# A change to a kernel

A Trainium2 kernel in raw Bass. Each change is traced through the code before it is run; then its result is given, and at the end why.

## The inputs

From the reference program:

~~~python
D_MODEL = 1024
BATCH = 1
SEQ = 512
DEPTH = 1
MIX_WIDTH = D_MODEL
DA_HEADS = 4
DA_QK_DIM = 64
DA_V_DIM = 2 * DA_QK_DIM
DA_WIDTH = DA_HEADS * DA_V_DIM
RET_HEADS = 4
RET_QK_DIM = 64
RET_V_DIM = 2 * RET_QK_DIM
RET_WIDTH = RET_HEADS * RET_V_DIM
Q_BLOCK = 128
RET_CHUNK = 128
EPS = 1e-6
DA_Q_COLS = DA_HEADS * 2 * DA_QK_DIM
DA_K_COLS = DA_HEADS * 2 * DA_QK_DIM
DA_V_COLS = DA_WIDTH
DA_G_COLS = DA_WIDTH
RET_Q_COLS = RET_HEADS * RET_QK_DIM
RET_K_COLS = RET_HEADS * RET_QK_DIM
RET_V_COLS = RET_WIDTH
RET_G_COLS = RET_WIDTH
IN_WIDTH = DA_Q_COLS + DA_K_COLS + DA_V_COLS + DA_G_COLS + RET_Q_COLS + RET_K_COLS + RET_V_COLS + RET_G_COLS
CONV_WIDTH = D_MODEL
CONV_K = 3
N_Q_HEADS = 16
N_KV_HEADS = 4
HEAD_DIM = 64
ATTN_WIDTH = N_Q_HEADS * HEAD_DIM
KV_WIDTH = N_KV_HEADS * HEAD_DIM
WINDOW = 128
BLOCK = 128
N_BRANCHES = 2
NEG_INF = -1e30
IN_COLS = sum(IN_SIZES)
SPLIT_POINTS = tuple(int(c) for c in np.cumsum(IN_SIZES)[:-1])
_drawn_inputs = setup_inputs
def setup_inputs(seed=0):
    out = dict(first_inputs(seed))
    for name, value in second_inputs(seed + 1).items():
        if name != "x":
            out[name + "_2"] = value
    return out
def setup_inputs(seed=0):
    import zlib
    import numpy as np
    out = dict(_drawn_inputs(seed))
    spreads = {}
    factors = {'norm_w': 3.102,
     'q_norm_w': 8.0,
     'k_norm_w': 8.0,
     'lambda_q1': 64.0,
     'lambda_q2': 3.71,
     'lambda_k2': 5.695,
     'subln_w': 8.0,
     'q_norm_g_2': 39.417,
     'k_norm_g_2': 33.595,
     'sinks_2': 64.0,
     'gate_b_2': 64.0,
     'norm_g_2': 3.589}
    for name, (base, spread) in spreads.items():
        noise = np.random.default_rng([zlib.crc32(name.encode()), seed]).standard_normal(out[name].shape)
        drawn = base * np.exp(spread * noise) if base else spread * noise
        out[name] = __import__('jax').numpy.asarray(drawn.astype(out[name].dtype))
    for name, factor in factors.items():
        out[name] = (out[name] * factor).astype(out[name].dtype)
    return out
~~~

## The kernel

This version passes the check below. Parts that the changes do not touch are left out, as marked.

~~~python
from contextlib import ExitStack
import concourse.bass as bass
from concourse import mybir
F32 = mybir.dt.float32
F32R = mybir.dt.float32r
I32 = mybir.dt.int32
ALU = mybir.AluOpType
ACT = mybir.ActivationFunctionType
AXX = mybir.AxisListType.X
P = 128
S = 512
ST = S // P
D = 1024
KC = D // P
EPS = 1e-6
LAMBDA_INIT = 0.8 - 0.6
HD = 64
QK_SCALE = HD ** -0.5
DA_HEADS = 4
RET_HEADS = 4
KV_HEADS = 4
GROUP = 4
TAB = (2 * ST - 1) * P
CENTRE = (ST - 1) * P
BIG = 1e30
R_GATE = 3 * KC
R_KW = R_GATE + 2 * KC
ROWS = R_KW + 5
SLOTS = 4
SPLIT_AHEAD = 2
RSQRT_SEED = 0x5F3759DF
NAT, TRA = "natural", "transposed"
(U_K, U_Q, U_V, U_RQK, U_RV, U_GA, U_GR, U_O0, U_O1, U_KV, U_Q20, U_Q21, U_Z0, U_Z1) = range(14)
U_CONV = 14
U_GATE_A = U_CONV + KC
U_GATE_B = U_GATE_A + KC // 2
U_OUT = U_GATE_B + KC // 2
UNITS = U_OUT + 2
PIECES = 4 * UNITS
# ... lines 40 to 58 left out
UNIT = [unit_columns(u) for u in range(UNITS)]
NATURAL_BEFORE = [sum(UNIT[v][0] == NAT for v in range(u)) for u in range(UNITS)]
DA_STEPS = DA_HEADS * ST
WIN_STEPS = ST * KV_HEADS
DA_FIRST = 4 * U_RQK
RET_FIRST = DA_STEPS + 6
WIN_FIRST = 4 * U_Z0 + 5
XS_HOOKS = (9, 10, 11, 12, 13, 14, 20, 21)
TURNS = [("KT", U_Q, 0), ("QT", U_V, 0), ("KT2", U_Q20, 0), ("QT2", U_Q21, 0), ("QT2", U_Z0, 4)]
def steps_after(n, half):
    out = []
    i = 2 * n + half
    if 0 <= i < 4:
        out.append(("XT", 4 + i))
    i = 2 * (n - 4 * U_O1 - 1) + half
    if 0 <= i < 4:
        out.append(("XT", KC + i))
    i = 2 * (n - 4 * U_KV) + half - 1
    if 0 <= i < 4:
        out.append(("XT", KC + 4 + i))
    for b, unit in enumerate((U_K, U_KV)):
        i = 2 * (n - 4 * unit) + half
        if i == 4:
            out.append(("RS_X", b))
        if i == 6:
            out.append(("RS_ROW", b))
    if (n, half) == (2, 1):
        out.append(("ROWS", 0))
    i = 2 * (n - 4 * U_GA) + half
    if 2 <= i < 2 + 2 * KC and i % 2 == 0:
        out.append(("GATE", i // 2 - 1))
    for kind, unit, first in TURNS:
        j = 2 * (n - 4 * unit) + half - (4 if kind == "QT" else 3)
        if 0 <= j < 4:
            out.append((kind, first + j))
    i = 2 * (n - 4 * U_KV) + half
    if i in XS_HOOKS:
        out.append(("XS", XS_HOOKS.index(i)))
    if (n, half) == (3, 0):
        out.append(("DECAYS", 0))
    g = 2 * (n - DA_FIRST) + half
    if 3 <= g < DA_STEPS + 3:
        out.append(("AV", g - 3))
    if 2 <= g < DA_STEPS + 2:
        out.append(("TW", g - 2))
    if 0 <= g < DA_STEPS:
        out.append(("S", g))
# ... lines 106 to 117 left out
    h, odd = divmod(g - RET_FIRST, 2)
    if not odd:
        if 0 <= h < RET_HEADS:
            out += [("KV", h), ("RS", h)]
        if 1 <= h < RET_HEADS + 1:
            out.append(("RA", h - 1))
    finals = {20: 0, 21: 1, 23: 2, 25: 3, 27: 4, 29: 5, 31: 6, 34: 7}
    if g in finals:
        out.append(("F", finals[g]))
    if odd and 1 <= h < RET_HEADS + 1:
        out.append(("RB", h - 1))
    k, phase = divmod(2 * (n - WIN_FIRST) + half, 3)
    if phase == 0:
# ... lines 131 to 145 left out
def tiles_wait(n, half):
    k, phase = divmod(2 * (n - WIN_FIRST) + half, 3)
    return half == 1 and 0 <= k < WIN_STEPS + 2 and phase in (0, 1)
STEPS = {(n, half): steps_after(n, half) for n in range(PIECES) for half in range(2)}
BANK_T_USERS = ("KT", "QT", "TW", "F", "KT2", "QT2", "TP")
T_USE = {}
# ... lines 152 to 156 left out
def tiles_done(n, half):
    u, q = divmod(n, 4)
    if UNIT[u][0] == TRA:
        return [(u, q)] if half == 1 else []
    return [(u, 2 * half), (u, 2 * half + 1)] if q == 3 else []
def build(nc, a):
    with ExitStack() as ctx:
        def sb(name, shape, dt=F32, stack=ctx):
            return stack.enter_context(nc.sbuf_tensor(name, shape, dt))
        def sem(name):
            return ctx.enter_context(nc.semaphore(name))
# ... lines 168 to 174 left out
        ident = sb("ident", [P, P])
        mask = sb("mask", [P, 2 * P])
        own = sb("own", [P, P])
        cols = sb("cols", [P, ROWS])
        norm_cols = sb("norm_cols", [P, 2 * KC])
        qws = sb("qws", [P, 1]); q2ws = sb("q2ws", [P, 1]); sub_s = sb("sub_s", [P, 1])
        lam_s = sb("lam_s", [P, 2]); lam_e = sb("lam_e", [P, 2]); neg_lam = sb("neg_lam", [P, 1])
        lam_j = sb("lam_j", [P, HD])
        dec = sb("dec", [P, 8]); dec_a = sb("dec_a", [P, 8]); dec_e = sb("dec_e", [P, 8])
# ... lines 184 to 198 left out
        kw, qw, k2w, q2w, sub_w = (cols[:, r:r + 1] for r in range(R_KW, ROWS))
        start = ExitStack()
        x_in = sb("x_in", [P, ST, D], stack=start)
        sq_x = sb("sq_x", [P, ST, D], stack=start)
        norm_rows = sb("norm_rows", [2 * KC, P], stack=start)
        rows = sb("rows", [ROWS, P], stack=start); lam_v = sb("lam_v", [P, 4, HD], stack=start)
# ... lines 205 to 216 left out
        prob = sb("prob", [P, 2, 2, S], stack=one)
# ... lines 218 to 221 left out
        sq = sb("sq", [P, S], stack=one)
# ... lines 223 to 236 left out
        stage = prob[:].rearrange("p a b s -> p (a b) s")
# ... lines 238 to 270 left out
        def q2(h):
            if h < 8:
                return q2_stack[:, h, :].rearrange("p (s q) -> p s q", s=ST)
            return (yc_hi if h < 12 else yc_lo)[:, 2:2 + ST, (h % 4) * P:(h % 4 + 1) * P]
        def halves(c):
            return (slice(0, HD), slice(HD, P))[::1 - 2 * c]
        stage2 = prob2[:].rearrange("p a b s -> p (a b s)").rearrange("p (t s) -> p t s", t=4)
        proj = ctx.enter_context(nc.psum_tensor("proj", [P, SLOTS, S], F32))
        score = ctx.enter_context(nc.psum_tensor("score", [P, 2, S], F32))
        bank_t = ctx.enter_context(nc.psum_tensor("bank_t", [P, S], F32))
        bank_o = ctx.enter_context(nc.psum_tensor("bank_o", [P, S], F32))
        def o2_heads(rows_, odd):
            return bank_o[rows_, :].rearrange("p (c odd q) -> p c odd q", c=2, odd=2)[:, :, odd, :]
        x_landed = [sem(f"x_landed{s}") for s in range(ST)]
# ... lines 285 to 287 left out
        rows_turned = sem("rows_turned")
        raw_landed = [sem(f"raw_landed{i}") for i in range(SLOTS)]
        hi_done = sem("hi_done")
        w_split = sem("w_split")
        piece_done = sem("piece_done")
        natural_done = sem("natural_done")
        evacuated = [sem(f"evacuated{b}") for b in range(SLOTS)]
        xt_done = sem("xt_done")
        xt_hi_done = sem("xt_hi_done")
        xt_split = sem("xt_split")
# ... lines 298 to 300 left out
        rs_done = sem("rs_done")
        diag_done = sem("diag_done"); rs_turned = sem("rs_turned"); rs_row_done = sem("rs_row_done")
        xt_scaled = sem("xt_scaled")
        dec_abs = sem("dec_abs"); dec_exp = sem("dec_exp")
        lam_sum = sem("lam_sum"); lam_exp = sem("lam_exp")
        weights_ready = sem("weights_ready")
# ... lines 307 to 333 left out
        def wait_tile(eng, u, j):
            if UNIT[u][0] == NAT and j < 3:
                eng.wait_ge(natural_done, 3 * NATURAL_BEFORE[u] + j + 1)
            else:
                eng.wait_ge(piece_done, 4 * u + j + 1)
        def wait_evacuated(eng, u, j):
            eng.wait_ge(evacuated[j], u + 1)
        def bank(u, j):
            return proj[:, j, :]
        turn_banks = [bank_t, bank_o]
        xt_banks = [score[:, 0, :], score[:, 1, :], bank_o[:], bank_t[:]]
        N_PARAMS = 18
        block = ctx.enter_context(nc.Block())
        @block.sync
        def _(sp):
            def load_piece(n):
                u, q = divmod(n, 4)
                kind, cols = UNIT[u]
                if kind == NAT:
                    w, c = cols[0]
                    src = a[w][0, 256 * q:256 * q + 256, c:c + 512].rearrange("(k p) c -> p k c", p=P)
                    dst = w_raw[:, n % SLOTS, :].rearrange("p (k c) -> p k c", k=2)
                else:
                    w, c = cols[q]
                    src = a[w][0, :, c:c + P].rearrange("(k p) c -> p k c", p=P)
                    dst = w_raw[:, n % SLOTS, :].rearrange("p (k c) -> p k c", k=KC)
                sp.dma_start(dst, src).then_inc(raw_landed[n % SLOTS], 16)
            for s in range(ST):
                sp.dma_start(x_in[:, s, :], a["x"][0, s * P:(s + 1) * P, :]).then_inc(x_landed[s], 16)
                if s == 1:
                    load_piece(0)
            def load_parameters():
                sp.dma_start(rows[0:R_GATE, :], a["conv_w_2"][0].rearrange("k (t p) -> (k t) p", p=P)).then_inc(params, 16)
                sp.dma_start(rows[R_GATE:R_KW, :], a["gate_b_2"].rearrange("o (t p) -> (o t) p", p=P)).then_inc(params, 16)
                for i, w in enumerate(("k_norm_w", "q_norm_w", "k_norm_g_2", "q_norm_g_2")):
                    for h in range(2):
                        sp.dma_start(rows[R_KW + i:R_KW + i + 1, h * HD:(h + 1) * HD], a[w]).then_inc(params, 16)
                sp.dma_start(rows[ROWS - 1:ROWS, :], a["subln_w"]).then_inc(params, 16)
                for i, w in enumerate(("lambda_q1", "lambda_q2", "lambda_k1", "lambda_k2")):
                    sp.dma_start(lam_v[:, i, :], a[w][0, :].partition_broadcast(P)).then_inc(params, 16)
                for i, w in enumerate(("ret_decay_fwd", "ret_decay_bwd")):
                    sp.dma_start(dec[:, 4 * i:4 * i + 4], a[w][0, :].partition_broadcast(P)).then_inc(params, 16)
                sp.dma_start(sink[:], a["sinks_2"][0, :].partition_broadcast(P)).then_inc(params, 16)
            for n in range(1, PIECES):
                if n == SLOTS:
                    load_parameters()
                if n >= SLOTS:
                    sp.wait_ge(piece_done, n - SLOTS + 1)
                load_piece(n)
            for h in range(2):
                for s in range(ST):
                    wait_evacuated(sp, U_OUT + h, s)
                    sp.dma_start(a["out"][0, s * P:(s + 1) * P, h * 512:(h + 1) * 512],
                                 x1[:, s, h * 512:(h + 1) * 512]).then_inc(out_written, 16)
            sp.wait_ge(out_written, 16 * 2 * ST)
        @block.gpsimd
        def _(pool):
            pool.memset(ident[:], 0.0).then_inc(pool_chain, 1)
            pool.wait_ge(pool_chain, 1)
            pool.affine_select(out=ident[:], in_=ident[:], compare_op=ALU.not_equal, fill=1.0, base=0,
                               pattern=[[-1, P]], channel_multiplier=1).then_inc(setup, 1)
            pool.iota(table[:, 0, :].bitcast(I32), pattern=[[1, TAB]], base=-CENTRE, channel_multiplier=-1).then_inc(setup, 1)
            pool.memset(mask[:], 0.0).then_inc(pool_chain, 1)
            pool.wait_ge(pool_chain, 2)
            pool.affine_select(out=mask[:], in_=mask[:], compare_op=ALU.is_ge, fill=BIG, base=P,
                               pattern=[[-1, 2 * P]], channel_multiplier=1).then_inc(pool_chain, 1)
            pool.wait_ge(pool_chain, 3)
            pool.affine_select(out=mask[:], in_=mask[:], compare_op=ALU.is_ge, fill=BIG, base=-1,
                               pattern=[[1, 2 * P]], channel_multiplier=-1).then_inc(pool_chain, 1)
            pool.memset(own[:], 1.0).then_inc(pool_chain, 1)
            pool.wait_ge(pool_chain, 5)
            pool.affine_select(out=own[:], in_=own[:], compare_op=ALU.is_ge, fill=0.0, base=0,
                               pattern=[[1, P]], channel_multiplier=-1).then_inc(setup_mask, 1)
            for n in range(PIECES):
                slot = n % SLOTS
                pool.wait_ge(raw_landed[slot], 16 * (n // SLOTS) + 16)
                if n >= SLOTS:
                    pool.wait_ge(piece_done, n - SLOTS + 1)
                pool.tensor_scalar(w_hi[:, slot, :], w_raw[:, slot, :], 1.0, 1.0, ALU.mult, ALU.mult).then_inc(hi_done, 1)
        @block.scalar
        def _(act):
# ... lines 415 to 417 left out
            def done(ins):
                chain[0] += 1
                ins.then_inc(act_chain, 1)
                act.wait_ge(act_chain, chain[0])
            def take_xt(m):
                b, c = divmod(m, KC)
                act.wait_ge(xt_done, m + 1)
                if m == KC + 4:
                    act.wait_ge(ssq_done, 3 * ST)
                act.activation(x_raw[b][0][:, c, :], xt_banks[c % 4], ACT.Copy, scale=norm_cols[:, m:m + 1]).then_inc(xt_hi_done, 1)
            def row_squares(s):
                act.wait_ge(x_landed[s], 16)
                act.activation(sq_x[:, s, :], x_in[:, s, :], ACT.Square, accum_out=ssq[:, s:s + 1]).then_inc(ssq_done, 1)
            row_squares(0)
            row_squares(1)
            act.wait_ge(norms_ready, 1)
            for c in range(4):
                take_xt(c)
            row_squares(2)
            row_squares(3)
            squares = [0]
            def square(dst, src):
                if squares[0]:
                    act.wait_ge(sq_used, squares[0])
                act.activation(dst, src, ACT.Square).then_inc(sq_done, 1)
                squares[0] += 1
            def distance_table(h):
                act.activation(table[:, h % 2, :], diff[:], ACT.Abs, scale=2.0 ** (-8.0 * (h + 1) / DA_HEADS)).then_inc(distance_done, 1)
            last_tanh = ()
            def take_low(m):
                act.wait_ge(av2_done, m + 1)
                if m:
                    act.wait_ge(o2_gated, m)
                for odd in range(2):
                    act.activation(o2_sum[odd * HD:(odd + 1) * HD, :, :], o2_heads(slice(HD, P), odd), ACT.Copy).then_inc(o2_low, 1)
            def take_retention(m):
                act.wait_ge(rt_done, m + 1)
                if m == 6:
                    act.wait_ge(av_done, DA_STEPS)
                dst = rkT[:, m, :] if m < 2 else q_decT[:, m - 2, :] if m < 6 else rqT[:, m - 6, :]
                act.activation(dst, score[:, m % 2, :], ACT.Copy).then_inc(rt_free, 1)
            for n in range(PIECES):
                for half in range(2):
# ... lines 461 to 463 left out
                    for u, j in tiles_done(n, half):
# ... lines 465 to 468 left out
                        wait_tile(act, u, j)
                        b = bank(u, j)
                        if u in (U_K, U_Q):
                            if u == U_Q:
                                act.wait_ge(heads_done, ST)
                            act.wait_ge(rs_done, 1)
                            act.activation(stage[:, j, :], b, ACT.Copy, scale=rs_x[:, 0, j:j + 1]).then_inc(evacuated[j], 1)
                            if u == U_K:
                                wait_evacuated(act, u, j)
                                square(sq[:], stage[:, j, :])
                        elif u == U_V:
                            act.wait_ge(t_done, T_USE[("KT", 3)] + 1)
                            act.activation(va[:, j, :], b, ACT.Copy, scale=rs_x[:, 0, j:j + 1]).then_inc(evacuated[j], 1)
                        elif u == U_RQK:
                            act.wait_ge(t_done, T_USE[("KT", 3)] + 1)
                            act.activation(rqk[:, j, 0:256], b[:, 0:256], ACT.Copy, scale=rs_x[:, 0, j:j + 1])
# ... lines 485 to 524 left out
                            last_tanh = (u, j)
                            if u < U_GATE_A:
                                act.activation(th2[:], b, ACT.Tanh, scale=0.5).then_inc(th_done, 1)
                            else:
                                t = 2 * ((u - U_GATE_A) % (KC // 2)) + j // 2 + (KC if u >= U_GATE_B else 0)
                                act.activation(th2[:], b, ACT.Tanh, bias=half_b[:, t:t + 1], scale=0.5).then_inc(evacuated[j], 1)
                    if (n, half) == (4 * U_Q + 3, 1):
                        for j in range(ST):
                            wait_evacuated(act, U_Q, j)
                            square(sq[:], stage[:, j, :])
                    for kind, m in STEPS[(n, half)]:
                        if kind == "XT":
                            take_xt(m)
                        elif kind == "RS_ROW":
                            act.wait_ge(rs_turned, m + 1)
                            act.activation(rs_row[m], bank_o[:], ACT.Copy).then_inc(rs_row_done, 1)
                        elif kind == "ROWS":
                            act.wait_ge(dec_abs, 1)
                            act.activation(dec_e[:], dec_a[:], ACT.Exp, scale=-1.0).then_inc(dec_exp, 1)
                            act.wait_ge(lam_sum, 1)
                            act.activation(lam_e[:], lam_s[:], ACT.Exp).then_inc(lam_exp, 1)
                        elif kind == "KT":
                            if m == 0:
                                act.wait_ge(weights_ready, 1)
                            act.wait_ge(t_done, T_USE[(kind, m)] + 1)
                            for mp in range(2):
# ... lines 551 to 554 left out
                        elif kind == "QT":
                            act.wait_ge(t_done, T_USE[(kind, m)] + 1)
                            for mp in range(2):
                                here, _ = halves(mp)
                                act.activation(q_stack[here, 2 * m + mp, :], bank_t[here, :], ACT.Copy, scale=qws[here, :]).then_inc(qk_hi_done, 1)
                        elif kind == "TW":
                            act.wait_ge(t_done, T_USE[(kind, m)] + 1)
                            if m >= 2:
                                act.wait_ge(av_done, m - 1)
                            act.activation(wT[:, m % 2, :], bank_t[:], ACT.Copy).then_inc(t_free, 1)
                        elif kind == "S":
                            act.wait_ge(neg_max, m + 1)
# ... lines 567 to 587 left out
                        elif kind == "KT2":
                            act.wait_ge(t_done, T_USE[(kind, m)] + 1)
                            act.activation(k2_hi[:, m, :], bank_t[:], ACT.Copy, scale=k2w).then_inc(qk2_hi_done, 1)
                        elif kind == "QT2":
                            act.wait_ge(t_done, T_USE[(kind, m)] + 1)
# ... lines 593 to 611 left out
                        elif kind == "TP":
                            tiles = 1 if m < KV_HEADS else 2
                            act.wait_ge(pT_done, m + 1)
                            if m:
                                act.wait_ge(av2_done, m)
                            act.activation(pT_hi[:, 0:tiles, :, :], pT[:, 0:tiles, :, :], ACT.Copy).then_inc(pT_hi_done, 1)
                    if (n, half) == (4 * U_V, 0):
                        act.wait_ge(diff_done, 1)
                        act.wait_ge(rs_turned, 1)
                        distance_table(0)
                        distance_table(1)
                    if (n, half) == (4 * U_RQK, 0):
                        act.wait_ge(decay_arg, 1)
# ... lines 625 to 630 left out
        def _(dve):
            chain = [0]
            def done(ins):
                chain[0] += 1
                ins.then_inc(dve_chain, 1)
                dve.wait_ge(dve_chain, chain[0])
            def rsqrt(n, width):
                v, y, t = rs_v[:, 0:n], rs_y[:, 0:n], rs_t[:, 0:n]
                done(dve.tensor_scalar(v, v, 1.0 / width, EPS, ALU.mult, ALU.add))
                done(dve.tensor_scalar(t.bitcast(I32), v.bitcast(I32), 1, None, ALU.logical_shift_right))
                done(dve.tensor_scalar(y.bitcast(I32), t.bitcast(I32), -1.0, float(RSQRT_SEED), ALU.mult, ALU.add))
                for _ in range(3):
                    done(dve.scalar_tensor_tensor(out=t, in0=y, scalar=-0.5, in1=y, op0=ALU.mult, op1=ALU.mult))
                    done(dve.tensor_tensor(t, t, v, ALU.mult))
                    done(dve.scalar_tensor_tensor(out=y, in0=t, scalar=1.5, in1=y, op0=ALU.add, op1=ALU.mult))
            def take_xt_low(m):
                b, c = divmod(m, KC)
                dve.wait_ge(xt_hi_done, m + 1)
                dve.scalar_tensor_tensor(out=x_raw[b][1][:, c, :], in0=xt_banks[c % 4], scalar=norm_cols[:, m:m + 1],
                                         in1=x_raw[b][0][:, c, :].bitcast(F32), op0=ALU.mult, op1=ALU.subtract).then_inc(xt_split, 1)
            def split_piece(n):
                slot = n % SLOTS
                dve.wait_ge(hi_done, n + 1)
                dve.tensor_tensor(w_lo[:, slot, :], w_raw[:, slot, :], w_hi[:, slot, :].bitcast(F32),
                                  ALU.subtract).then_inc(w_split, 1)
            dve.wait_ge(norms_turned, 1)
            dve.tensor_copy(norm_cols[:], bank_t[:, 0:2 * KC]).then_inc(norms_ready, 1)
            dve.wait_ge(norms_ready, 1)
            split_piece(0)
            for c in range(4):
                take_xt_low(c)
            split_piece(1)
            def prepare_parameters():
                dve.wait_ge(params, 16 * N_PARAMS)
                done(dve.tensor_scalar(dec_a[:], dec[:], -1.0, None, ALU.mult))
                dve.tensor_tensor(dec_a[:], dec_a[:], dec[:], ALU.max).then_inc(dec_abs, 1)
                dve.wait_ge(rows_turned, 1)
                done(dve.tensor_copy(cols[:], bank_t[:, 0:ROWS]))
                done(dve.tensor_tensor_reduce(lam_j[:], lam_v[:, 0, :], lam_v[:, 2, :], 1.0, 0.0, ALU.mult, ALU.add, lam_s[:, 0:1]))
                dve.tensor_tensor_reduce(lam_j[:], lam_v[:, 1, :], lam_v[:, 3, :], 1.0, 0.0, ALU.mult, ALU.add,
                                         lam_s[:, 1:2]).then_inc(lam_sum, 1)
                dve.tensor_scalar(q2ws[:], q2w, QK_SCALE, None, ALU.mult)
                dve.tensor_scalar(sub_s[:], sub_w, 1.0 - LAMBDA_INIT, 0.5, ALU.mult, ALU.mult)
                dve.tensor_scalar(neg_sink[:], sink[:], -1.0, None, ALU.mult)
                dve.tensor_scalar(half_b[:], gate_b, 0.5, None, ALU.mult)
                dve.tensor_scalar(qws[:], qw, QK_SCALE, None, ALU.mult).then_inc(weights_ready, 1)
                dve.wait_ge(dec_exp, 1)
                done(dve.tensor_scalar(dec_z[:], dec_e[:], 2.0, None, ALU.add))
                done(dve.reciprocal(dec_z[:], dec_z[:]))
                done(dve.tensor_tensor(dec_z[:], dec_z[:], dec_e[:], ALU.mult))
                done(dve.tensor_tensor(dec_q[:], dec_z[:], dec_z[:], ALU.mult))
                done(dve.tensor_scalar(dec_p[:], dec_q[:], 1.0 / 17, None, ALU.mult))
                for k in range(15, 2, -2):
                    done(dve.scalar_tensor_tensor(out=dec_p[:], in0=dec_p[:], scalar=1.0 / k, in1=dec_q[:], op0=ALU.add, op1=ALU.mult))
                done(dve.scalar_tensor_tensor(out=dec_p[:], in0=dec_p[:], scalar=1.0, in1=dec_z[:], op0=ALU.add, op1=ALU.mult))
                done(dve.tensor_scalar(dec_p[:], dec_p[:], 2.0, None, ALU.mult))
                done(dve.scalar_tensor_tensor(out=log_g[:], in0=dec[:], scalar=0.0, in1=dec_p[:], op0=ALU.min, op1=ALU.subtract))
                done(dve.tensor_scalar(neg_log_b[:], log_g[:, 4:8], -1.0, None, ALU.mult))
                dve.wait_ge(lam_exp, 1)
                done(dve.scalar_tensor_tensor(out=neg_lam[:], in0=lam_e[:, 1:2], scalar=LAMBDA_INIT, in1=lam_e[:, 0:1],
                                              op0=ALU.subtract, op1=ALU.subtract))
                dve.wait_ge(setup, 2)
                dve.tensor_copy(diff[:], table[:, 0, :].bitcast(I32)).then_inc(diff_done, 1)
            def prepare_decays():
                dve.wait_ge(diff_done, 1)
                minus_p = diff[:, CENTRE:CENTRE + 1]
                for k, (sign, steps) in enumerate(((-1.0, 1.0), (1.0, P), (1.0, P - 1.0), (-1.0, 0.0))):
                    dve.tensor_scalar(steps_to[:, k:k + 1], minus_p, sign, float(steps), ALU.mult, ALU.add).then_inc(dve_chain, 1)
                    chain[0] += 1
                dve.wait_ge(dve_chain, chain[0])
                for k in range(4):
                    dve.tensor_scalar(ret_c[:, k, :], log_g[:, 4 * (k % 2):4 * (k % 2) + 4], steps_to[:, k:k + 1], None, ALU.mult)
                dve.tensor_scalar(ret_c[:, 4:6, :], log_g[:].rearrange("p (c h) -> p c h", c=2), float(P), None, ALU.mult)
                near = diff[:, CENTRE:CENTRE + P]
                for h in range(RET_HEADS):
                    done(dve.tensor_scalar(dmat[:, h, :], near, neg_log_b[:, h:h + 1], None, ALU.mult))
                    last = dve.scalar_tensor_tensor(out=dmat[:, h, :], in0=near, scalar=log_g[:, h:h + 1], in1=dmat[:, h, :],
                                                    op0=ALU.mult, op1=ALU.min)
                last.then_inc(decay_arg, 1)
            sums = [0]
            def head_sums(dst, buf, heads):
                sums[0] += 1
                dve.wait_ge(sq_done, sums[0])
                dve.tensor_reduce(dst, buf.rearrange("p (h d) -> p h d", h=heads), AXX, ALU.add).then_inc(sq_used, 1)
# ... lines 715 to 803 left out
            def take_steps(n, half):
                for kind, m in STEPS[(n, half)]:
                    if kind == "XT":
                        take_xt_low(m)
                    elif kind == "RS_X":
# ... lines 809 to 814 left out
                        if m == 0:
                            dve.tensor_scalar(rs_k[:], rs_y[:, 0:ST], QK_SCALE, None, ALU.mult)
                        dve.tensor_copy(rs_x[:, m, :], rs_y[:, 0:ST]).then_inc(rs_done, 1)
                        dve.memset(ones[m], 1.0)
                        dve.tensor_tensor(diag[m].rearrange("p (s r) -> p s r", s=ST), ident[:].unsqueeze(1).broadcast_to([P, ST, P]),
                                          rs_y[:, 0:ST].unsqueeze(2).broadcast_to([P, ST, P]), ALU.mult).then_inc(diag_done, 1)
                        dve.wait_ge(diag_done, m + 1)
                    elif kind == "ROWS":
                        prepare_parameters()
                    elif kind == "DECAYS":
                        prepare_decays()
                    elif kind in ("KT", "QT"):
                        for mp in range(2):
                            here, there = halves(mp)
                            dve.wait_ge(qk_hi_done, 2 * T_USE[(kind, m)] + mp + 1)
                            dst, high, scale = (k_lo2, k_hi2, kw) if kind == "KT" else (q_stack, q_stack, qws)
                            b = turn_banks[m % 2 if kind == "KT" else 0]
                            for r in ((here, there) if kind == "KT" else (there,)):
# ... lines 833 to 859 left out
                    elif kind == "S":
# ... lines 861 to 867 left out
                        for mp in range(2):
                            dve.tensor_tensor_reduce(prob[:, sl, mp, :], score[:, mp, :], table[:, h % 2, CENTRE - i * P:CENTRE - i * P + S],
                                                     1.0, -3e38, ALU.subtract, ALU.max, mx[:, sl, mp:mp + 1]).then_inc(score_read, 1)
                        dve.wait_ge(score_read, 2 * m + 2)
                        dve.tensor_scalar(neg_mx[:, sl, :], mx[:, sl, :], -1.0, None, ALU.mult).then_inc(neg_max, 1)
                    elif kind == "W":
                        sl = m % 2
# ... lines 875 to 981 left out
                    elif kind == "AG":
# ... lines 983 to 985 left out
                        for odd in range(2):
                            r = slice(odd * HD, (odd + 1) * HD)
                            dve.wait_ge(o2_low, 2 * m + odd + 1)
                            dve.tensor_tensor(o2_sum[r, :, :], o2_heads(slice(0, HD), odd), o2_sum[r, :, :], ALU.add).then_inc(o2_summed, 1)
                        dve.wait_ge(o2_summed, 2 * m + 2)
                        g2 = gT2[:, 2 * j:2 * j + 2, i * P:(i + 1) * P]
                        dve.scalar_tensor_tensor(out=g2, in0=o2_sum[:], scalar=0.5, in1=g2, op0=ALU.mult, op1=ALU.mult).then_inc(o2_gated, 1)
                    elif kind == "OS":
                        dve.wait_ge(o2_gated, WIN_STEPS)
                        done(dve.tensor_copy(o2_hi[:, m, :], gT2[:, m, :]))
                        dve.tensor_tensor(o2_lo[:, m, :], gT2[:, m, :], o2_hi[:, m, :].bitcast(F32), ALU.subtract).then_inc(o2_split, 1)
            for n in range(PIECES):
                if n + SPLIT_AHEAD < PIECES:
                    split_piece(n + SPLIT_AHEAD)
                for half in range(2):
                    if n < WIN_FIRST:
                        take_tiles(n, half)
                    take_steps(n, half)
                    if half == 0 and tiles_wait(n - 1, 1):
                        take_tiles(n - 1, 1)
                    if n >= WIN_FIRST and not tiles_wait(n, half):
                        take_tiles(n, half)
        @block.tensor
        def _(pe):
            def products(out, left, right, first, last):
                pe.matmul(out, left[0], right[0], start=first, stop=False)
                pe.matmul(out, left[0], right[1], start=False, stop=False)
                return pe.matmul(out, left[1], right[0], start=False, stop=last)
            def transposes(step, sources, outs):
                if step[0] == "TP" and step[1]:
                    pe.wait_ge(pT_done, step[1])
                elif step[0] == "KT":
                    if step[1] >= 2:
                        pe.wait_ge(t_free, T_USE[step] - 1)
                elif T_USE[step]:
                    pe.wait_ge(t_free, T_USE[step])
                for src, dst in zip(sources, outs):
                    last = pe.transpose(dst, src, ident[:])
                last.then_inc(t_done, 1)
            def quarters(t):
                return [t[:, c * P:(c + 1) * P] for c in range(4)]
            def step(kind, m):
                if kind == "XT":
                    b, c = divmod(m, KC)
                    if b:
                        for s in range(ST):
                            wait_evacuated(pe, U_O0 + c // 4, s)
                    if c >= 4:
                        pe.wait_ge(xt_split, m - 3)
                    for src, dst in zip([x_rows[b][:, s, c * P:(c + 1) * P] for s in range(ST)], quarters(xt_banks[c % 4])):
                        last = pe.transpose(dst, src, ident[:])
                    last.then_inc(xt_done, 1)
                elif kind == "RS_ROW":
                    pe.wait_ge(diag_done, m + 1)
                    pe.wait_ge(xt_split, KC * m + KC - 1)
                    pe.matmul(bank_o[:], ones[m], diag[m], start=True, stop=True).then_inc(rs_turned, 1)
                elif kind == "ROWS":
                    pe.wait_ge(params, 16 * N_PARAMS)
                    pe.wait_ge(xt_split, KC)
                    pe.transpose(bank_t[:, 0:ROWS], rows[:], ident[0:ROWS, 0:ROWS]).then_inc(rows_turned, 1)
                elif kind in ("KT", "QT"):
                    pe.wait_ge(heads_done, ST if kind == "KT" else 2 * ST)
                    src = k_heads if kind == "KT" else stage
                    transposes((kind, m), [src[:, s, m * P:(m + 1) * P] for s in range(ST)], quarters(turn_banks[m % 2 if kind == "KT" else 0]))
                elif kind == "S":
                    h, i = divmod(m, ST)
# ... lines 1052 to 1063 left out
                elif kind == "AV":
                    h, i = divmod(m, ST)
                    pe.wait_ge(t_free, T_USE[("TW", m)] + 1)
                    if m == 0:
                        for j in range(ST):
                            wait_evacuated(pe, U_V, j)
                    if i == 0 and h:
                        pe.wait_ge(o_free, h)
# ... lines 1072 to 1146 left out
                elif kind == "AV2":
# ... lines 1148 to 1156 left out
                    for c in range(tiles):
                        v_parts = v2[:, i - c, j, :, :].rearrange("p c d -> p (c d)")
                        pe.matmul(bank_o[:], v_parts, pT_hi[:, c, :, :].rearrange("p r q -> p (r q)"), start=c == 0, stop=False)
                        last = pe.matmul(bank_o[:], v_parts, pT_lo[:, c, :, :].rearrange("p r q -> p (r q)"), start=False, stop=c == tiles - 1)
                    last.then_inc(av2_done, 1)
            pe.wait_ge(setup, 1)
            pe.wait_ge(norms_landed, 32)
            pe.transpose(bank_t[:, 0:2 * KC], norm_rows[:], ident[0:2 * KC, 0:2 * KC]).then_inc(norms_turned, 1)
            pe.wait_ge(norms_ready, 1)
            for s in range(ST):
                pe.wait_ge(x_landed[s], 16)
                for c in range(4):
                    last = pe.transpose(xt_banks[c][:, s * P:(s + 1) * P], x_in[:, s, c * P:(c + 1) * P], ident[:])
                    if s == ST - 1:
                        last.then_inc(xt_done, 1)
            for n in range(PIECES):
                u, q = divmod(n, 4)
                slot = n % SLOTS
                if u in (U_KV, U_Q20, U_Q21):
                    left = x_raw[1]
                elif u in (U_O0, U_O1):
                    left = (mix_hi, mix_lo)
                elif u >= U_OUT:
                    left = (yc_hi, yc_lo)
                else:
                    left = (xt_hi, xt_lo)
                if UNIT[u][0] == NAT:
                    w = [t[:, slot, :].rearrange("p (k c) -> p k c", k=2) for t in (w_hi, w_lo)]
                    order = [(kk, s) for kk in range(2) for s in range(ST)] if q < 3 else [(kk, s) for s in range(ST) for kk in range(2)]
                    for e, (kk, s) in enumerate(order):
                        if q == 0 and kk == 0 and u:
                            pe.wait_ge(evacuated[s], u)
                        if u in (U_K, U_KV) and (s == 0 or q == 3):
                            pe.wait_ge(xt_split, (KC if u == U_KV else 0) + 2 * q + kk + 1)
                        if u == U_O0 and (s == 0 or q == 3):
                            pe.wait_ge(mixed, 2 * q + kk + 1)
                        if u == U_OUT and (s == 0 or q == 3):
                            pe.wait_ge(merged, 2 * q + kk + 1)
                        if e == 0:
                            pe.wait_ge(w_split, n + 1)
                        k = 2 * q + kk
                        last = products(bank(u, s), [t[:, k, s * P:(s + 1) * P] for t in left], [t[:, kk, :] for t in w],
                                        k == 0, k == KC - 1)
                        if e == 7:
                            last.then_inc(piece_done, 1)
                        elif q == 3 and kk == 1:
                            last.then_inc(natural_done, 1)
# ... lines 1204 to 1206 left out
                else:
# ... lines 1208 to 1217 left out
                    pe.wait_ge(evacuated[q], u)
                    pe.wait_ge(w_split, n + 1)
                    for k in range(KC):
                        last = products(bank(u, q), [t[:, k, :] for t in w], [t[:, k, :] for t in right], k == 0, k == KC - 1)
                        if k == KC - 1:
                            last.then_inc(piece_done, 1)
                        if k % 4 == 3:
                            for kind, m in STEPS[(n, k // 4)]:
                                step(kind, m)
_INS = ["x", "norm_w", "w_in", "q_norm_w", "k_norm_w", "lambda_q1", "lambda_k1", "lambda_q2", "lambda_k2", "subln_w",
        "ret_decay_fwd", "ret_decay_bwd", "w_out", "norm_g_2", "w_in_2", "conv_w_2", "q_norm_g_2", "k_norm_g_2",
        "sinks_2", "w_conv_out_2", "w_attn_out_2", "gate_b_2", "w_out_2"]
def kernel(**inputs):
# ... lines 1231 to 1236 left out
    for name in _INS:
        v = _np.ascontiguousarray(inputs[name])
        arrays[f"in_{name}_dram"] = v
        args[name] = nc.dram_tensor(f"in_{name}_dram", v.shape, _mybir.dt.from_np(v.dtype), kind="ExternalInput").ap()
    args["out"] = nc.dram_tensor("out_0_dram", (1, S, D), _mybir.dt.float32, kind="ExternalOutput").ap()
# ... lines 1242 to 1245 left out
~~~

## The check

Each version is built for the chip and then run in the instruction-level simulator with its race detector on. The run must end, and the outputs must be finite and agree with the reference within bounds. A version can fail by a data race, a semaphore race, a deadlock, NaN or inf, wrong values, a read of memory that it has not written, or a refusal by the build. The simulator fills memory that was never written with NaN and refuses most reads of bytes that still belong to an earlier tile.

## Change 1, to the kernel above

~~~diff
--- before.py
+++ after.py
@@ -27,7 +27,7 @@
 R_KW = R_GATE + 2 * KC
 ROWS = R_KW + 5
 SLOTS = 4
-SPLIT_AHEAD = 2
+SPLIT_AHEAD = 3
 RSQRT_SEED = 0x5F3759DF
 NAT, TRA = "natural", "transposed"
 (U_K, U_Q, U_V, U_RQK, U_RV, U_GA, U_GR, U_O0, U_O1, U_KV, U_Q20, U_Q21, U_Z0, U_Z1) = range(14)
@@ -68,8 +68,8 @@
 def steps_after(n, half):
     out = []
     i = 2 * n + half
-    if 0 <= i < 4:
-        out.append(("XT", 4 + i))
+    if 0 <= i < 6:
+        out.append(("XT", 2 + i))
     i = 2 * (n - 4 * U_O1 - 1) + half
     if 0 <= i < 4:
         out.append(("XT", KC + i))
@@ -84,6 +84,8 @@
             out.append(("RS_ROW", b))
     if (n, half) == (2, 1):
         out.append(("ROWS", 0))
+    if (n, half) == (4 * U_V, 1):
+        out.append(("PARAMS", 0))
     i = 2 * (n - 4 * U_GA) + half
     if 2 <= i < 2 + 2 * KC and i % 2 == 0:
         out.append(("GATE", i // 2 - 1))
@@ -94,7 +96,7 @@
     i = 2 * (n - 4 * U_KV) + half
     if i in XS_HOOKS:
         out.append(("XS", XS_HOOKS.index(i)))
-    if (n, half) == (3, 0):
+    if (n, half) == (4 * U_V + 2, 1):
         out.append(("DECAYS", 0))
     g = 2 * (n - DA_FIRST) + half
     if 3 <= g < DA_STEPS + 3:
@@ -121,7 +123,7 @@
             out += [("KV", h), ("RS", h)]
         if 1 <= h < RET_HEADS + 1:
             out.append(("RA", h - 1))
-    finals = {20: 0, 21: 1, 23: 2, 25: 3, 27: 4, 29: 5, 31: 6, 34: 7}
+    finals = {21: 0, 22: 1, 23: 2, 25: 3, 27: 4, 29: 5, 33: 6, 35: 7}
     if g in finals:
         out.append(("F", finals[g]))
     if odd and 1 <= h < RET_HEADS + 1:
@@ -358,10 +360,10 @@
                     src = a[w][0, :, c:c + P].rearrange("(k p) c -> p k c", p=P)
                     dst = w_raw[:, n % SLOTS, :].rearrange("p (k c) -> p k c", k=KC)
                 sp.dma_start(dst, src).then_inc(raw_landed[n % SLOTS], 16)
-            for s in range(ST):
-                sp.dma_start(x_in[:, s, :], a["x"][0, s * P:(s + 1) * P, :]).then_inc(x_landed[s], 16)
-                if s == 1:
-                    load_piece(0)
+            for i in range(4):
+                cols_i = slice(256 * i, 256 * i + 256)
+                sp.dma_start(x_in[:, :, cols_i], a["x"][0, :, cols_i].rearrange("(s p) c -> p s c", p=P)).then_inc(x_landed[i], 16)
+                load_piece(i)
             def load_parameters():
                 sp.dma_start(rows[0:R_GATE, :], a["conv_w_2"][0].rearrange("k (t p) -> (k t) p", p=P)).then_inc(params, 16)
                 sp.dma_start(rows[R_GATE:R_KW, :], a["gate_b_2"].rearrange("o (t p) -> (o t) p", p=P)).then_inc(params, 16)
@@ -374,11 +376,9 @@
                 for i, w in enumerate(("ret_decay_fwd", "ret_decay_bwd")):
                     sp.dma_start(dec[:, 4 * i:4 * i + 4], a[w][0, :].partition_broadcast(P)).then_inc(params, 16)
                 sp.dma_start(sink[:], a["sinks_2"][0, :].partition_broadcast(P)).then_inc(params, 16)
-            for n in range(1, PIECES):
-                if n == SLOTS:
-                    load_parameters()
-                if n >= SLOTS:
-                    sp.wait_ge(piece_done, n - SLOTS + 1)
+            load_parameters()
+            for n in range(SLOTS, PIECES):
+                sp.wait_ge(piece_done, n - SLOTS + 1)
                 load_piece(n)
             for h in range(2):
                 for s in range(ST):
@@ -426,15 +426,12 @@
                     act.wait_ge(ssq_done, 3 * ST)
                 act.activation(x_raw[b][0][:, c, :], xt_banks[c % 4], ACT.Copy, scale=norm_cols[:, m:m + 1]).then_inc(xt_hi_done, 1)
             def row_squares(s):
-                act.wait_ge(x_landed[s], 16)
+                for i in range(4):
+                    act.wait_ge(x_landed[i], 16)
                 act.activation(sq_x[:, s, :], x_in[:, s, :], ACT.Square, accum_out=ssq[:, s:s + 1]).then_inc(ssq_done, 1)
-            row_squares(0)
-            row_squares(1)
             act.wait_ge(norms_ready, 1)
-            for c in range(4):
-                take_xt(c)
-            row_squares(2)
-            row_squares(3)
+            take_xt(0)
+            take_xt(1)
             squares = [0]
             def square(dst, src):
                 if squares[0]:
@@ -473,9 +470,6 @@
                                 act.wait_ge(heads_done, ST)
                             act.wait_ge(rs_done, 1)
                             act.activation(stage[:, j, :], b, ACT.Copy, scale=rs_x[:, 0, j:j + 1]).then_inc(evacuated[j], 1)
-                            if u == U_K:
-                                wait_evacuated(act, u, j)
-                                square(sq[:], stage[:, j, :])
                         elif u == U_V:
                             act.wait_ge(t_done, T_USE[("KT", 3)] + 1)
                             act.activation(va[:, j, :], b, ACT.Copy, scale=rs_x[:, 0, j:j + 1]).then_inc(evacuated[j], 1)
@@ -528,6 +522,10 @@
                             else:
                                 t = 2 * ((u - U_GATE_A) % (KC // 2)) + j // 2 + (KC if u >= U_GATE_B else 0)
                                 act.activation(th2[:], b, ACT.Tanh, bias=half_b[:, t:t + 1], scale=0.5).then_inc(evacuated[j], 1)
+                    if n == 4 * U_K + 3:
+                        for j in (2 * half, 2 * half + 1):
+                            wait_evacuated(act, U_K, j)
+                            square(sq[:], stage[:, j, :])
                     if (n, half) == (4 * U_Q + 3, 1):
                         for j in range(ST):
                             wait_evacuated(act, U_Q, j)
@@ -535,10 +533,13 @@
                     for kind, m in STEPS[(n, half)]:
                         if kind == "XT":
                             take_xt(m)
+                            if m in (4, 5):
+                                row_squares(2 * m - 8)
+                                row_squares(2 * m - 7)
                         elif kind == "RS_ROW":
                             act.wait_ge(rs_turned, m + 1)
                             act.activation(rs_row[m], bank_o[:], ACT.Copy).then_inc(rs_row_done, 1)
-                        elif kind == "ROWS":
+                        elif kind == "PARAMS":
                             act.wait_ge(dec_abs, 1)
                             act.activation(dec_e[:], dec_a[:], ACT.Exp, scale=-1.0).then_inc(dec_exp, 1)
                             act.wait_ge(lam_sum, 1)
@@ -615,7 +616,7 @@
                             if m:
                                 act.wait_ge(av2_done, m)
                             act.activation(pT_hi[:, 0:tiles, :, :], pT[:, 0:tiles, :, :], ACT.Copy).then_inc(pT_hi_done, 1)
-                    if (n, half) == (4 * U_V, 0):
+                    if (n, half) == (4 * U_V + 3, 0):
                         act.wait_ge(diff_done, 1)
                         act.wait_ge(rs_turned, 1)
                         distance_table(0)
@@ -657,23 +658,24 @@
             dve.tensor_copy(norm_cols[:], bank_t[:, 0:2 * KC]).then_inc(norms_ready, 1)
             dve.wait_ge(norms_ready, 1)
             split_piece(0)
-            for c in range(4):
-                take_xt_low(c)
+            take_xt_low(0)
+            take_xt_low(1)
             split_piece(1)
-            def prepare_parameters():
+            def prepare_columns():
                 dve.wait_ge(params, 16 * N_PARAMS)
-                done(dve.tensor_scalar(dec_a[:], dec[:], -1.0, None, ALU.mult))
-                dve.tensor_tensor(dec_a[:], dec_a[:], dec[:], ALU.max).then_inc(dec_abs, 1)
                 dve.wait_ge(rows_turned, 1)
-                done(dve.tensor_copy(cols[:], bank_t[:, 0:ROWS]))
+                done(dve.tensor_copy(cols[:], score[:, 0, 0:ROWS]))
                 done(dve.tensor_tensor_reduce(lam_j[:], lam_v[:, 0, :], lam_v[:, 2, :], 1.0, 0.0, ALU.mult, ALU.add, lam_s[:, 0:1]))
                 dve.tensor_tensor_reduce(lam_j[:], lam_v[:, 1, :], lam_v[:, 3, :], 1.0, 0.0, ALU.mult, ALU.add,
                                          lam_s[:, 1:2]).then_inc(lam_sum, 1)
+                dve.tensor_scalar(qws[:], qw, QK_SCALE, None, ALU.mult).then_inc(weights_ready, 1)
+            def prepare_parameters():
+                done(dve.tensor_scalar(dec_a[:], dec[:], -1.0, None, ALU.mult))
+                dve.tensor_tensor(dec_a[:], dec_a[:], dec[:], ALU.max).then_inc(dec_abs, 1)
                 dve.tensor_scalar(q2ws[:], q2w, QK_SCALE, None, ALU.mult)
                 dve.tensor_scalar(sub_s[:], sub_w, 1.0 - LAMBDA_INIT, 0.5, ALU.mult, ALU.mult)
                 dve.tensor_scalar(neg_sink[:], sink[:], -1.0, None, ALU.mult)
                 dve.tensor_scalar(half_b[:], gate_b, 0.5, None, ALU.mult)
-                dve.tensor_scalar(qws[:], qw, QK_SCALE, None, ALU.mult).then_inc(weights_ready, 1)
                 dve.wait_ge(dec_exp, 1)
                 done(dve.tensor_scalar(dec_z[:], dec_e[:], 2.0, None, ALU.add))
                 done(dve.reciprocal(dec_z[:], dec_z[:]))
@@ -820,6 +822,8 @@
                                           rs_y[:, 0:ST].unsqueeze(2).broadcast_to([P, ST, P]), ALU.mult).then_inc(diag_done, 1)
                         dve.wait_ge(diag_done, m + 1)
                     elif kind == "ROWS":
+                        prepare_columns()
+                    elif kind == "PARAMS":
                         prepare_parameters()
                     elif kind == "DECAYS":
                         prepare_decays()
@@ -995,9 +999,9 @@
                         done(dve.tensor_copy(o2_hi[:, m, :], gT2[:, m, :]))
                         dve.tensor_tensor(o2_lo[:, m, :], gT2[:, m, :], o2_hi[:, m, :].bitcast(F32), ALU.subtract).then_inc(o2_split, 1)
             for n in range(PIECES):
-                if n + SPLIT_AHEAD < PIECES:
-                    split_piece(n + SPLIT_AHEAD)
                 for half in range(2):
+                    if half == 1 and n + SPLIT_AHEAD < PIECES:
+                        split_piece(n + SPLIT_AHEAD)
                     if n < WIN_FIRST:
                         take_tiles(n, half)
                     take_steps(n, half)
@@ -1005,6 +1009,8 @@
                         take_tiles(n - 1, 1)
                     if n >= WIN_FIRST and not tiles_wait(n, half):
                         take_tiles(n, half)
+                    if (n, half) == (0, 0):
+                        split_piece(2)
         @block.tensor
         def _(pe):
             def products(out, left, right, first, last):
@@ -1030,6 +1036,10 @@
                     if b:
                         for s in range(ST):
                             wait_evacuated(pe, U_O0 + c // 4, s)
+                    if b == 0 and c % 2 == 0:
+                        pe.wait_ge(x_landed[c // 2], 16)
+                    if m == 3:
+                        pe.wait_ge(norms_ready, 1)
                     if c >= 4:
                         pe.wait_ge(xt_split, m - 3)
                     for src, dst in zip([x_rows[b][:, s, c * P:(c + 1) * P] for s in range(ST)], quarters(xt_banks[c % 4])):
@@ -1041,8 +1051,8 @@
                     pe.matmul(bank_o[:], ones[m], diag[m], start=True, stop=True).then_inc(rs_turned, 1)
                 elif kind == "ROWS":
                     pe.wait_ge(params, 16 * N_PARAMS)
-                    pe.wait_ge(xt_split, KC)
-                    pe.transpose(bank_t[:, 0:ROWS], rows[:], ident[0:ROWS, 0:ROWS]).then_inc(rows_turned, 1)
+                    pe.wait_ge(xt_split, 5)
+                    pe.transpose(score[:, 0, 0:ROWS], rows[:], ident[0:ROWS, 0:ROWS]).then_inc(rows_turned, 1)
                 elif kind in ("KT", "QT"):
                     pe.wait_ge(heads_done, ST if kind == "KT" else 2 * ST)
                     src = k_heads if kind == "KT" else stage
@@ -1160,15 +1170,10 @@
                         last = pe.matmul(bank_o[:], v_parts, pT_lo[:, c, :, :].rearrange("p r q -> p (r q)"), start=False, stop=c == tiles - 1)
                     last.then_inc(av2_done, 1)
             pe.wait_ge(setup, 1)
+            step("XT", 0)
             pe.wait_ge(norms_landed, 32)
             pe.transpose(bank_t[:, 0:2 * KC], norm_rows[:], ident[0:2 * KC, 0:2 * KC]).then_inc(norms_turned, 1)
-            pe.wait_ge(norms_ready, 1)
-            for s in range(ST):
-                pe.wait_ge(x_landed[s], 16)
-                for c in range(4):
-                    last = pe.transpose(xt_banks[c][:, s * P:(s + 1) * P], x_in[:, s, c * P:(c + 1) * P], ident[:])
-                    if s == ST - 1:
-                        last.then_inc(xt_done, 1)
+            step("XT", 1)
             for n in range(PIECES):
                 u, q = divmod(n, 4)
                 slot = n % SLOTS
@@ -1183,6 +1188,24 @@
                 if UNIT[u][0] == NAT:
                     w = [t[:, slot, :].rearrange("p (k c) -> p k c", k=2) for t in (w_hi, w_lo)]
                     order = [(kk, s) for kk in range(2) for s in range(ST)] if q < 3 else [(kk, s) for s in range(ST) for kk in range(2)]
+                    if n == 0:
+                        order = []
+                        for kk in range(2):
+                            for l, r in ((0, 0), (1, 0), (0, 1)):
+                                if l == r:
+                                    pe.wait_ge(hi_done, 1)
+                                    pe.wait_ge(xt_hi_done, kk + 1)
+                                elif l:
+                                    pe.wait_ge(xt_split, kk + 1)
+                                else:
+                                    pe.wait_ge(w_split, 1)
+                                for s in range(ST):
+                                    last = pe.matmul(bank(u, s), left[l][:, kk, s * P:(s + 1) * P], w[r][:, kk, :],
+                                                     start=kk + l + r == 0, stop=False)
+                            if kk:
+                                last.then_inc(piece_done, 1)
+                            for kind, m in STEPS[(0, kk)]:
+                                step(kind, m)
                     for e, (kk, s) in enumerate(order):
                         if q == 0 and kk == 0 and u:
                             pe.wait_ge(evacuated[s], u)
~~~

### Trace

1. The hunks, in order.
 - `SPLIT_AHEAD` goes from 2 to 3. This touches `w_lo`, `w_raw`, `w_hi`.
 - XT steps for branch 0 become m = 2..7 at i = 0..5.
 - A PARAMS step appears at (8,1). DECAYS moves from (3,0) to (10,1). The `finals` keys move.
 - x loads are split by 256 columns, and pieces 0..3 are loaded between them. Parameters load before piece 4.
 - ACT: `row_squares` moves into XT m = 4, 5; the prologue takes XT 0, 1; U_K squares move after the tile loop; the Exps move to PARAMS; the distance tables move to (11,0).
 - DVE: the prologue takes 0, 1; `prepare_columns` reads `score[:, 0, 0:ROWS]`; splits move to half 1, with split 2 at (0,0).
 - PE: XT waits change, ROWS writes score bank 0, the prologue is rewritten, and piece 0 gets its own order.

2. Loads. Each x DMA increments its own `x_landed[i]` by 16, one DMA per semaphore. `cols_i` does not clash with `cols`. Pieces 0..3 use slots 0..3, so no wait is needed. Pieces 4 and up wait `piece_done >= n - 3`, as before. The parameters' count stays 2+8+1+4+2+1 = 18.

3. PE prologue. `step("XT", 0)` waits `x_landed[0]` and transposes into score bank 0. The norms transpose writes `bank_t`, and `step("XT", 1)` writes score bank 1. `xt_banks[3]` is `bank_t`, whose norm columns DVE reads; m = 3 waits `norms_ready`, set by that read. `xt_done` climbs one per tile in order, so ACT's `xt_done >= m + 1` holds.
 `x_rows[b]` is defined in unseen lines; for b = 0 it is taken as `x_in`, since the old steps 4..7 used it too. c odd inherits the wait of c−1, as each DMA covers two c.

4. Piece 0. kk = 0 runs hi·hi after `hi_done >= 1` and `xt_hi_done >= 1`, lo·hi after `xt_split >= 1`, hi·lo after `w_split >= 1`. `start` is true only for kk + l + r = 0, one start in each of four banks. Then STEPS (0,0): XT 2, 3; kk = 1; `piece_done` on the last; STEPS (0,1): XT 4, 5. Do the steps get issued twice, through the left-out lines at the end of the NAT branch? Those lines sit inside the loop over e in their likely position, and `order` is empty for n = 0. The visible `e == 7` increment is inside it. The exact text is not shown.
 Does `left` use the buffer ACT writes? `xt_hi`, `xt_lo` against `x_raw[0]` rests on an unseen alias, and is the one the earlier kernel used.

5. XT order on ACT and DVE. XT 2, 3 at (0,0), 4, 5 at (0,1), 6 at (1,0), 7 at (1,1): i = 0 gives m = 2, so one per half: i = 2n + half. Correction to step 4: (0,0) gives XT 2, (0,1) XT 3, (1,0) XT 4, (1,1) XT 5, (2,0) XT 6, (2,1) XT 7. Piece 1 (n = 1) uses k = 2, 3, waiting `xt_split >= 3` and 4; PE has issued XT 2, 3 before it. Piece 2 needs 5, 6 and has XT 4, 5; piece 3 needs 7, 8 and has XT 6, 7. Each closes.

6. Does DVE reach those in time? DVE order: split 0, low 0, low 1, split 1, low 2 at (0,0), split 2, then half 1: split 3, low 3. PE piece 1 waits `w_split >= 2` and `xt_split >= 3, 4`. Split 3 waits `hi_done >= 4`; pool's n = 3 waits only `raw_landed[3]`, so it completes. n = 1, half 1 gives split 4: `hi_done >= 5` needs pool at `piece_done >= 1` and piece 4 landed, which needs `piece_done >= 1`. Piece 0 needs splits 0 and lows 0, 1, all earlier. Generally at (n,1) split n+3 needs `piece_done >= n`, meaning pieces 0..n−1. DVE work before it lies in steps up to (n,0), and split n−1 was earlier. Piece n−1's last steps need DVE work up to (n−1,1), also earlier. With later windows, `take_tiles(n-1, 1)` comes at (n,0), before split n+3; the PE's evacuation waits at piece n's start are after piece n−1. No cycle. For a TRA unit, `piece_done` of n−1 is on k = 7, before its second steps. The end condition n + 3 < PIECES covers the last split.
 Does `w_lo` slot reuse stay ordered? Slot (n+3)%4 was read by piece n−1; `hi_done >= n + 4` is posted by pool after `piece_done >= n`. Closed.

7. ROWS at (2,1). PE has XT 7 before ROWS in `steps_after`, since XT is appended first. XT 7 uses `bank_t`; XT 4 uses score bank 0. ROWS waits `xt_split >= 5`, so DVE's low 4 has read score bank 0. ACT's read of it preceded that through `xt_hi_done`. DVE's order: low 7, then RS_X? b = 0, i = 2n + half = 4 at (2,0), so RS_X before; then `prepare_columns` waits `rows_turned`. Next writer of score 0: score steps and `take_retention`, much later. KT in `turn_banks` uses `bank_t` and `bank_o`.

8. RS_X at (2,0) needs `ssq_done`. ACT's row_squares run at XT 4 and 5, at (1,0) and (1,1): rows 0, 1 and 2, 3. They wait on all x loads. `ssq_done` after row 3 is increments 1..4 in order, as before. Does RS_X's wait fit? Lines 809–814 are left out; the m = 0 wait was for the same total. ACT reaches it before (2,0). PE RS_ROW at i = 6 is (3,0), and waits `xt_split >= 7`, which covers `bank_o` (c = 6). `bank_o` in the KT turn m odd: its order against rs_row's copy rests, at m = 1, on `heads_done`. KT first at j = 0: 2(n−4)+half = 3, so (5,1), m = 1 at (6,0). ACT's RS_ROW copy at (3,0) and tile order: `heads_done` for KT comes from DVE after U_K tiles; ACT's squares at (3,0) come before its RS_ROW. Does PE wait for the copy of `bank_o` at KT 1?

9. That suspicion is followed. KT 1 writes `bank_o` after `heads_done >= ST`. Heads need the last square, at ACT (3,1), after RS_ROW at (3,0) on ACT. ScalarE is strict FIFO, and the copy precedes squares 2, 3, whose `sq_done` feeds `head_sums`. The order before the change was similar: RS_ROW at (3,0), tiles 2, 3 at (3,1). Closed on the same chain.

10. U_K squares. `n == 3`: half 0 squares j = 0, 1, half 1 j = 2, 3, matching `tiles_done(3, half)` → (0, 2·half), (0, 2·half+1). `wait_evacuated` is self-satisfied. `square` k waits `sq_used >= k`; DVE consumes head_sums per tile in `take_tiles`. DVE needs `sq_done 1` at (3,0), and ACT produces it without help from DVE work at (3,0) or later; `rs_done` was posted at (2,0). Closed.

11. ACT RS_ROW at (3,0) waits `rs_turned`, from PE after `diag_done`, which DVE posted at (2,0). PE issues RS_ROW in piece 3's first steps. Piece 3's waits are w_split 4 and `xt_split 8`. Closed.

12. `weights_ready`: `qws` is written in `prepare_columns` at (2,1), and KT's ACT use waits it. `kw` in `cols` follows by `done`. `lam_sum` is posted there too. `q2ws`, `neg_sink`, `half_b` and `sub_s` now follow at (8,1) and lose `weights_ready` behind them. Who orders `q2ws`, `half_b` for ACT? ACT's QT2 comes near unit 11, and U_GATE_A near piece 88; the DVE in PARAMS later issues 17 `done`-waited operations and `diff_done`. ACT waits `diff_done >= 1` at (11,0), which sits after the last of PARAMS on DVE. The Vector queue is in-order, and `done` waits on later completions; this orders those writes. `sub_s` and `q2ws` on DVE itself are covered by the same `done` waits. `dec_a` input: the `params` wait at (2,1) precedes.

13. PARAMS cycle check at (8,1). DVE waits `dec_exp`; ACT at (8,1) waits `dec_abs`, `lam_sum`, gives `dec_exp`, `lam_exp`. ACT's earlier work at (8,1): TURNS QT at j = 2(n−8)+half−4, from (10,0); KT at 2(n−4)+half−3 = 0..3, done by (7,0). Tiles of U_V come at n = 11. Closed. `setup >= 2` is early.

14. DECAYS at (10,1) waits `diff_done`, satisfied in order. `dec_*` chain precedes. ACT at (11,0) writes `table[:, 0]` after `diff_done`, its read done. `decay_arg` is read by ACT at (12,0) after DVE's (10,1). QT steps share (10,1): QT m = 1. DECAYS is appended after QT. ACT's QT at (11,0) happens before distance tables. DA S step g = 0 is at n = DA_FIRST = 12, half 0, and uses the table from (11,0), via `distance_done`. Does the new place of `prepare_decays` overlap live memory? `dmat`, `ret_c`, `steps_to` are allocated in left-out lines; earlier the writes came at (3,0), so any aliasing with U_K or start buffers would be safer now.
 `lam_v`, `rows` are in the `start` stack, and are read at (2,1), no later than before. `dec` is persistent. `sink` and `diff` are read late: their homes are in unseen lines, but the first read of `dec` is under a persistent name.

15. `x_in` and `sq_x` sit in `start`; reuse by `one`. `sq_x` was written earlier at the prologue; now rows 2, 3 at (1,1). `stage` and `sq` are in `one`, first written at U_K evacuation, after `rs_done`, which depends on all `ssq_done`; `x_in` was read by XT 7 before piece 3. `w_raw` and x_raw are outside this. Evacuation of U_K waits natural_done of piece 3, after XT 7 in PE. `rows` transposed before piece 3 too; `lam_v` is read by DVE at (2,1), before `prepare_columns` ends; ACT writing `stage` at (3,0) waits only on `rs_done` at (2,0) and piece 3. Does anything order ACT's `stage` write after DVE's `lam_v` read? Before, DVE's read at (2,1) had the same relation, except that ACT's ROWS step at (2,1) waited `lam_sum >= 1` before ACT went on. That wait has moved to (8,1).

16. That lost wait is followed. ACT at (3,0) writes `stage` after `natural_done` for piece 3. PE piece 3 waits `w_split >= 4`, posted by split 3 at DVE (0,1), and `xt_split >= 8`, posted by low 7, at (2,1) just before `prepare_columns`. DVE split 5 comes at (2,1) before that. So nothing makes PE's piece 3 follow `lam_v` reads: `rows_turned` is PE's, and DVE's two reduces come after `done(cols)`. ACT RS_ROW comes after tiles. So if `lam_v` lies under memory in `one` written at U_K evacuation by ACT or by DVE, it is a race. DVE's writes there come after its own `done` waits, which cover those reads. ACT writes `stage` (`prob`, 16 KiB) and `sq`. `start` holds `x_in` 16 KiB, `sq_x` 16 KiB, `norm_rows` 512 B, `rows`, then `lam_v` 1 KiB, from about 33 KiB to 34 KiB. What `one` puts there is in left-out lines: tensors of lines 205–216 precede `prob`, and 218–221 lie between `prob` and `sq`. `prob` would have to span offset 33 KiB, or `sq` sit there. The layout cannot be formed.

17. `finals` keys. F 0, 1 move to g = 21, 22, and 6, 7 to 33, 35, in shared STEPS; T_USE is derived from STEPS over `BANK_T_USERS`, so indices follow. The RET schedule's readers are unseen.

18. Forecast. The waits seen close, with splits, PSUM banks and piece 0 ordered. The riskiest access is ACT's U_K write of `stage` or `sq` against DVE's `lam_v` read, where the `lam_sum` wait left; only the unseen layout decides it. The semaphores otherwise count as before, and the change carries matching adjustments throughout, so a pass is likelier, with a race as the alternative.

Verdict before the run: it passes the check (chance of passing: 62 in 100).

### Result

The version failed with a data race.

~~~text
RaceCondition: Single-core race (core 0)
WRITE(prob) without proper synchronization with prior op READ(lam_v) which is DVE instruction #34, but this WRITE is only synchronized with DVE instructions through #32.
Prior Instruction I-1759 : DVE TENSOR_TENSOR_REDUCE wait:S[dve_chain]>=14 out=[dt.float32@lam_j_set:[[64, 128], [1, 64]], dt.float32@lam_s_set:[[2, 128], [1, 1]]] in=[dt.float32@lam_v_set:[[256, 128], [1, 64]], dt.float32@lam_v_set+128:[[256, 128], [1, 64]], 0, 1] isa_opcode=174 verify=True op_name=TENSOR_TENSOR_REDUCE rd1_en=True subdim=0 shape=CustomDveShape.TTSS imm2=0.0 row=1 perf_max=0 stateful=False 
Current Instruction I-786 : ACT Activation wait:S[rs_done]>=1 out=[dt.float32@prob_set:[[2048, 128], [1, 512]]] in=[dt.float32@proj_set:[[2048, 128], [1, 512]], 0, dt.float32@rs_x_set:[[8, 128], [1, 1]], 0] func=ActivationFunctionType.Copy  update:S[evacuated0]++1
~~~

## Trying a fix

Step 16 found this fault. The WRITE(prob) is ACT's `stage` copy, I-786; the READ(lam_v) is the first lambda reduce, I-1759, DVE #34, past the #32 that ACT's waits cover. `lam_sum`, posted by the second reduce, must precede that copy.

~~~diff
--- before.py
+++ after.py
@@ -470,4 +470,5 @@
                                 act.wait_ge(heads_done, ST)
                             act.wait_ge(rs_done, 1)
+                            act.wait_ge(lam_sum, 1)
                             act.activation(stage[:, j, :], b, ACT.Copy, scale=rs_x[:, 0, j:j + 1]).then_inc(evacuated[j], 1)
                         elif u == U_V:
~~~

Both reduces finish before ACT's first write of `stage`, and `rows_turned` puts PE's read of `rows` before them too. DVE posts `lam_sum` at (2,1), needing only the parameters, ROWS and XT 7, all issued before ACT's (3,0), so no cycle arises. The semaphore reaches 1 once, so no count moves. What remains is a second fault behind this one, in the moved `finals` or in left-out aliases; a pass is likelier. Chance of passing: 84 in 100.

The patched version passed the check.

The run confirms the lost `lam_sum` order as the fault; the patched version was not run on a chip. The patch cures it: ACT's first write of `stage` now comes after both reduces. Waiting at ACT's (2,1) would also do. "needing only the parameters, ROWS and XT 7" is false: DVE first needs RS_X's sums and split 5, whose `hi_done >= 6` needs `piece_done >= 2`. The moved `finals` were not tested alone.

## Why change 1 failed

By the Trainium skill's architecture page, engines synchronize only through semaphores and unsynced access is a real hazard, so a chip could read overwritten lambda vectors. A buffer whose bytes are reused needs its last read ordered before another engine's write. Here ACT's ROWS step at (2,1) gave that order through `act.wait_ge(lam_sum, 1)`. The change moved the wait to (8,1) and left the reads at (2,1).

The trace in hindsight. Step 18 named this pair as the riskiest access, left it at "only the unseen layout decides it", and still held a pass likelier. The printed code leans towards an overlap: `x_in`, `sq_x`, `norm_rows`, `rows` and `lam_v` share a stack of their own, separate from `one`, and the old `lam_sum` wait stood before the first `stage` writes. Step 15 itself reasoned as though `one` reuses `start`.

Step 16's "about 33 KiB" holds as an offset from the base of `start` if the stack is packed: `x_in` and `sq_x` are 16 KiB each and the two row tensors 512 B each. Its size for `prob` is false: `prob` is 8 KiB per partition (2·2·512·4), not 16 KiB.

Step 4 first put XT 2, 3 in (0,0), which step 5 corrected. Step 7 names `take_retention` as a writer of score bank 0, but that function only reads `score`.

To carry over. When a wait moves to a later step, list every pair of accesses that it ordered, such as a last read before a write, including writes under another name in a stack that may reuse the bytes. An unanswered overlap there should lower the chance of passing.
